# A change to a kernel

A Trainium2 kernel in Tile. Each change is traced through the code before it is run; then its result is given, and at the end why.

## The inputs

From the reference program:

~~~python
D_MODEL = 1024
BATCH = 1
SEQ = 256
DEPTH = 2
N_NSA_HEADS = 8
N_NSA_KV = 2
NSA_GROUP = N_NSA_HEADS // N_NSA_KV
N_SB_HEADS = 4
N_FOX_HEADS = 4
HEAD_DIM = D_MODEL // (N_NSA_HEADS + N_SB_HEADS + N_FOX_HEADS)
MIX_WIDTH = (N_NSA_HEADS + N_SB_HEADS + N_FOX_HEADS) * HEAD_DIM
ROPE_DIM = HEAD_DIM // 4
ROPE_THETA = 500000.0
CMP_BLOCK = 32
CMP_STRIDE = 16
CMP_HIDDEN = HEAD_DIM
SEL_BLOCK = 64
SEL_TOPK = 16
WINDOW = 512
Q_BLOCK = 128
SEL_Q_BLOCK = 32
MEM_LEN = 256
N_MEM_HEADS = 4
MEM_HEAD_DIM = 64
D_FF = 2816
CONV_WIDTH = 3
EPS = 1e-6
NSA_Q = N_NSA_HEADS * HEAD_DIM
NSA_KV = N_NSA_KV * HEAD_DIM
NSA_GATES = 3 * N_NSA_HEADS
SB_W = N_SB_HEADS * HEAD_DIM
FOX_W = N_FOX_HEADS * HEAD_DIM
IN_COLS = NSA_Q + 6 * NSA_KV + NSA_GATES + 3 * SB_W + 3 * FOX_W + N_FOX_HEADS
GRID_W = 64
CTX_LEN = 256
N_MOD = 6
DN_QK_HEADS = 8
DN_V_HEADS = 16
DN_HEAD_DIM = 128
DN_REP = DN_V_HEADS // DN_QK_HEADS
DN_KEY_W = DN_QK_HEADS * DN_HEAD_DIM
DN_CONV = 5
DN_CHUNK = 64
def setup_inputs(seed=0):
    out = dict(first_inputs(seed))
    for name, value in second_inputs(seed + 1).items():
        if name != "x":
            out[name + "_2"] = value
    return out
def setup_inputs(seed=0):
    import zlib
    import numpy as np
    out = dict(_drawn_inputs(seed))
    spreads = {}
    factors = {'norm_mix': 2.997,
     'b_forget': 3.286,
     'cmp_pe_k': 8.0,
     'norm_cross': 8.0,
     'norm_mem': 7.036,
     'conv_b': 4.113,
     'norm1_g_2': 6.154,
     'norm2_g_2': 35.747,
     'final_g_2': 7.392,
     'dn_norm_g_2': 8.0,
     'att_qn_g_2': 8.0,
     'att_kn_g_2': 8.0}
    for name, (base, spread) in spreads.items():
        noise = np.random.default_rng([zlib.crc32(name.encode()), seed]).standard_normal(out[name].shape)
        drawn = base * np.exp(spread * noise) if base else spread * noise
        out[name] = jnp.asarray(drawn.astype(out[name].dtype))
    for name, factor in factors.items():
        out[name] = (out[name] * factor).astype(out[name].dtype)
    return out
~~~

## The kernel

This version passes the check below. Parts that the changes do not touch are left out, as marked.

~~~python
import numpy as np
import concourse.bass as bass
import concourse.bacc as _bacc
import concourse.tile as tile
from concourse import mybir
from concourse._compat import with_exitstack
from concourse.bass_utils import run_bass_kernel_spmd
F32 = mybir.dt.float32
F32R = mybir.dt.float32r
I32 = mybir.dt.int32
U32 = mybir.dt.uint32
AF = mybir.ActivationFunctionType
ALU = mybir.AluOpType
AX = mybir.AxisListType
PSUM = bass.MemoryType.PSUM
DRAM = bass.MemoryType.DRAM
D = 1024
S = 256
# ... lines 19 to 43 left out
def make_consts():
# ... lines 45 to 47 left out
    base, c1, c2, c3 = {}, {}, {}, {}
# ... lines 49 to 55 left out
    for tt in range(2):
# ... lines 57 to 63 left out
    for tt in range(2):
        sl = slice(tt * 128, tt * 128 + 128)
# ... lines 66 to 88 left out
    for tt in range(2):
        sl = slice(tt * 128, tt * 128 + 128)
# ... lines 91 to 93 left out
    for nm, c in (("cst0", base), ("cst1", c1), ("cst2", c2), ("cst3", c3)):
# ... lines 95 to 112 left out
def first_layout(a):
    L = {}
    vp = VecPack()
# ... lines 116 to 124 left out
        for nm in ("k", "v"):
# ... lines 126 to 130 left out
    rows = np.concatenate([np.arange(h * 64, h * 64 + 64) for h in IDX2HEAD] + [np.arange(512, 1024)])
    c2 = [np.arange(512), np.arange(512, 1024)]
    L["w_out"] = np.concatenate([pack(a["w_out"][i][rows], c2) for i in range(2)])
    for nm in ("w_mq", "w_mk"):
# ... lines 135 to 142 left out
        for nm in ("k", "v"):
# ... lines 144 to 153 left out
def second_layout(a):
    L = {}
    vp = VecPack()
# ... lines 157 to 162 left out
    for nm, key in (("dtb", "dn_dt_bias_2"), ("alog", "dn_a_log_2")):
# ... lines 164 to 188 left out
    L["att_kn"] = a["att_kn_g_2"][0]
    L["final_g"] = a["final_g_2"]
    return L, vp.offs
class Env:
    pass
def setup(ctx, tc, aps, voffs):
    E = Env()
    E.nc, E.tc, E.a, E.voffs = tc.nc, tc, aps, voffs
    E.ctx = ctx
    nc = tc.nc
    E.cp = ctx.enter_context(tc.tile_pool(name="const", bufs=1))
    E.wp = E.ps = E.nb = E.wu = None
    E.sp = SPL
    E.cst = {}
    load_const(E, E.cp, "cst0")
    E.ones = E.cp.tile([128, 128], F32, name="ones")
    nc.vector.memset(E.ones, 1.0)
    E.eps = E.cp.tile([128, 1], F32, name="eps")
    nc.vector.memset(E.eps, EPS)
    E.ident = C(E, "ident")
    E.vec = {}
    E.evn = 0
# ... lines 211 to 214 left out
    E.cst[name] = t
def C(E, name):
    k, o, n = COFF[name]
    return E.cst[k][:, o:o + n]
def V(E, pk, name):
    o, n = E.voffs[pk][name]
    return E.vec[pk][:, o:o + n]
def load_vec(E, pool, pk):
    t = pool.tile([128, E.a[pk].shape[1]], F32, name=pk)
    E.nc.scalar.dma_start(t, E.a[pk])
    E.vec[pk] = t
def flat(ap, off, parts, width):
    return bass.AP(tensor=ap.tensor, offset=ap.offset + off, ap=[[width, parts], [1, width]])
def wtile(E, ap, off, kt, width):
    out = []
    per = max(1, E.wu // width)
    tot = kt * width
    k0 = 0
    while k0 < kt:
        n = min(per, kt - k0)
        t = E.wp.tile([128, n * width], F32, name="w", tag="w")
        src = bass.AP(tensor=ap.tensor, offset=ap.offset + off + k0 * width,
                      ap=[[tot, 128], [1, n * width]])
        E.nc.sync.dma_start(t, src)
        out += [t[:, i * width:(i + 1) * width] for i in range(n)]
        k0 += n
    return out
class phase:
    def __init__(self, E, name, wb, side=None, wu=1024, **tags):
        self.wu = wu
        self.E, self.tags, self.name, self.wb, self.side = E, tags, name, wb, side
    def __enter__(self):
        E = self.E
# ... lines 248 to 254 stand in the diff
        if self.tags:
            self.c1.__exit__(*e)
        E.ps, E.wp, E.nb, E.wu = self.old
def bank(E, tag, name):
    return E.ps.tile([128, 512], F32, name=name, tag=tag, bufs=E.nb[tag])
def acc(E, name="acc"):
    return bank(E, "acc", name)
def pst(E, name="ps"):
    return bank(E, "ps", name)
def mm(E, out, lhsT, rhs, start, stop):
    E.nc.tensor.matmul(out, lhsT=lhsT, rhs=rhs, start=start, stop=stop)
def evac(E, out, in_):
    E.evn += 1
    if E.evn % 2:
        E.nc.scalar.copy(out, in_)
    else:
        E.nc.vector.tensor_copy(out, in_)
# ... lines 272 to 284 left out
def rstd(E, pool, x, n, w, name):
    nc = E.nc
    ss = pool.tile([128, n], F32, name=name + "ss", tag="ss")
    for t in range(n):
        sq = pool.tile([128, w], F32, name=name + "sq", tag="sq")
        nc.scalar.activation(sq, x[t], AF.Square, accum_out=ss[:, t:t + 1])
    return rsqrt(E, pool, ss, 1.0 / w, "rs")
def norm_T(E, pool, x, gain, name, shift=None, tag=None, side=None):
    hT = pool.tile([128, 8, 256], F32, name=name, tag=tag or "hT")
    with E.tc.tile_pool(name=name + "n", bufs=1, side=side) as tmp:
        norm_T_(E, tmp, x, gain, name, shift, hT)
    return hT
def norm_T_(E, pool, x, gain, name, shift, hT):
# ... lines 298 to 300 left out
    for t in range(2):
        y = pool.tile([128, D], F32, name=name + "xn", tag="xn", bufs=2)
        nc.vector.tensor_scalar(y, x[t], r[:, t:t + 1], None, op0=ALU.mult)
        xn.append(y)
    for c in range(8):
        if c % 2 == 0:
            p = pst(E)
        o = (c % 2) * 256
        for t in range(2):
            nc.tensor.transpose(p[:, o + t * 128:o + t * 128 + 128], xn[t][:, c * 128:c * 128 + 128], E.ident)
        if shift is None:
# ... lines 312 to 315 left out
        else:
            if c % 2:
                nc.vector.tensor_scalar(hT[:, c], p[:, o:o + 256], gain[:, c:c + 1], shift[:, c:c + 1],
                                        op0=ALU.mult, op1=ALU.add)
            else:
                nc.scalar.activation(hT[:, c], p[:, o:o + 256], AF.Identity, scale=gain[:, c:c + 1],
                                     bias=shift[:, c:c + 1])
def lin_rows(E, hT, w, width, fn):
    kt = len(w)
    p = [acc(E) for _ in range(2)]
    for k in range(kt):
        for tt in range(2):
            mm(E, p[tt][:, :width], hT[:, k, tt * 128:tt * 128 + 128], w[k], k == 0, k == kt - 1)
    for tt in range(2):
        fn(tt, p[tt][:, :width])
def lin_cols(E, hT, ap, off, nt, fn):
    for t in range(nt):
        w = wtile(E, ap, off + t * D * 128, 8, 128)
        o = acc(E)[:, 0:256]
        for k in range(8):
            mm(E, o, w[k], hT[:, k], k == 0, k == 7)
        fn(t, o)
def split(E, P, src, i):
    nc = E.nc
    n = src.shape[-1]
    h = P.tile([128, 512], F32R, name="sh", tag="h")[:, :n]
    l = P.tile([128, 512], F32R, name="sl", tag="l")[:, :n]
    hi, lo = E.sp[i % len(E.sp)]
    if hi:
        nc.vector.tensor_copy(h, src)
    else:
        nc.scalar.copy(h, src)
# ... lines 348 to 357 stand in the diff
            nc.vector.tensor_copy(hi, hT[:, k])
        else:
            nc.scalar.copy(hi, hT[:, k])
        eng = nc.vector if k % 2 else nc.gpsimd
        eng.tensor_tensor(out=lo, in0=hT[:, k], in1=hi.bitcast(F32), op=ALU.subtract)
    return xs
def lin_rows_split(E, P, xs, w, width, fn):
    p = [acc(E) for _ in range(2)]
    for k in range(len(w)):
        h, l = split(E, P, w[k], k)
        for tt in range(2):
            for q, (o, wp) in enumerate(((0, h), (0, l), (256, h))):
                mm(E, p[tt][:, :width], xs[:, k, o + tt * 128:o + tt * 128 + 128], wp[:, :width], k == 0 and q == 0,
                   k == len(w) - 1 and q == 2)
    for tt in range(2):
        fn(tt, p[tt][:, :width])
def lin_cols_split(E, P, xs, ap, off, nt, fn, tag="acc"):
    nc = E.nc
    for t in range(nt):
        p = bank(E, tag, "acs")
        ws = wtile(E, ap, off + t * D * 128, 2, 512)
        for o in (0, 4):
            h, l = split(E, P, ws[o // 4], o // 4)
            for k in range(4):
                c = slice(k * 128, k * 128 + 128)
                mm(E, p, h[:, c], xs[:, o + k], o + k == 0, False)
                mm(E, p[:, 0:256], l[:, c], xs[:, o + k, 0:256], False, o + k == 7)
        s = P.tile([128, 256], F32, name="ssum", tag="s", bufs=2)
        nc.scalar.copy(s, p[:, 256:512])
        nc.vector.tensor_tensor(out=s, in0=p[:, 0:256], in1=s, op=ALU.add)
        fn(t, s)
def softmax_pair(E, pool, logits, causal, rowbias, scale, wts, pv):
# ... lines 390 to 393 left out
    S_ = [pst(E, "S"), pst(E, "S")]
    for tt in range(2):
        for g in range(2):
            o, kl = seg[tt]
            logits(tt, g, S_[g][:, o:o + kl], kl)
    for g in range(2):
        s = S_[g]
        if rowbias is not None:
# ... lines 402 to 404 left out
        if causal:
            d = bass.AP(tensor=s.tensor, offset=s.offset, ap=[list(s.ap[0]), [256, 2], [1, 128]])
            nc.vector.tensor_tensor(out=d, in0=d, in1=C(E, "causal")[:, None, :].to_broadcast([128, 2, 128]),
                                    op=ALU.add)
        m = pool.tile([128, 2], F32, name="mx", tag="mx", bufs=4)
        p = pool.tile([128, 512], F32, name="P", tag="P", bufs=2)
        sm = pool.tile([128, 2], F32, name="sm", tag="sm", bufs=4)
        if not causal:
            nc.vector.tensor_reduce(out=m, in_=s.rearrange("p (t k) -> p t k", t=2), axis=AX.X, op=ALU.max, negate=True)
        for tt in range(2):
# ... lines 415 to 419 left out
        for tt in range(2):
            o, kl = seg[tt]
            nc.scalar.activation(p[:, o:o + kl], s[:, o:o + kl], AF.Exp, bias=m[:, tt:tt + 1], scale=scale,
                                 accum_out=sm[:, tt:tt + 1])
        nc.vector.reciprocal(sm, sm)
        for tt in range(2):
# ... lines 426 to 432 left out
        for src, dst in blocks:
            nc.tensor.transpose(t[:, dst:dst + 128], p[:, src:src + 128], E.ident)
        pt = pool.tile([128, 512], F32, name="PT", tag="PT", bufs=2)
# ... lines 436 to 443 left out
def first_layer(E, i, x, memT_d):
    nc, tc, a = E.nc, E.tc, E.a
    vec = lambda n: V(E, "vec1", n)
    NI = 1024 * 2844
    ctx_pools = []
    with tc.tile_pool(name=f"fl{i}", bufs=1) as P1:
        hT = norm_T(E, P1, x, vec(f"norm_mix{i}"), "hmix")
        ch = [len(c) for c in in_chunks()]
        offs = np.concatenate([[0], np.cumsum(ch)]) * 1024 + i * NI
        oT = P1.tile([128, 8, 256], F32, name="oT")
# ... lines 454 to 456 left out
        gs = P1.tile([128, 2, 24], F32, name="gs")
        PQc = tc.tile_pool(name=f"fq{i}", bufs=1)
        PQ = PQc.__enter__()
# ... lines 460 to 476 left out
        for kv in range(2):
# ... lines 478 to 485 left out
        for tt in range(2):
# ... lines 487 to 517 left out
        kb = PQ.tile([128, 2, 16, 30], F32, name="kb")
        hid_ps = acc(E, "hid")
        for kv, nm in enumerate("kv"):
            pe = vec(f"pe_{nm}{i}")
            for g in range(2):
                src = kd[:, 2 * kv + g]
# ... lines 524 to 543 left out
        P2, WK = P2c.__enter__(), WKc.__enter__()
        ptc = P2.tile([120, 256], F32, name="ptc")
        pT = pst(E)
        for tt in range(2):
# ... lines 548 to 550 left out
            s = WK.tile([128, 8, 15], F32, name="cs")
# ... lines 552 to 566 left out
        for j in range(4):
            o = acc(E, "o")[:, :256]
            mm(E, o, vbd[:, 2 * j:2 * j + 2].rearrange("p h d -> p (h d)"), ptc, True, False)
            for br in range(2):
                kt = qkT[:, 4 + br]
                def logits(tt, g, out, kl):
                    mm(E, out, qkT[g * 64:g * 64 + 64, j, tt * 128:tt * 128 + 128],
                       kt[g * 64:g * 64 + 64, 0:kl], True, True)
# ... lines 575 to 589 left out
        for tt in range(2):
# ... lines 591 to 605 left out
        for tt in range(2):
            nc.tensor.transpose(p2[:4, tt * 128:tt * 128 + 128], cc[:, tt], E.ident)
        nc.vector.tensor_copy(cT, p2[:4, 0:256])
        for pr in range(2):
            o = acc(E, "o")[:, :256]
            Z, L, AT = [], [], []
            for g in range(2):
# ... lines 613 to 623 left out
                nm = C(E, "nstrictT")
# ... lines 625 to 641 left out
        for pr in range(2):
            o = acc(E, "o")[:, :256]
            def logits(tt, g, out, kl):
                hh = 2 * pr + g
                mm(E, out, sT[g * 64:g * 64 + 64, 4 + pr, tt * 128:tt * 128 + 128],
                   sT[g * 64:g * 64 + 64, 6 + pr, 0:kl], True, False)
                mm(E, out, C(E, "nsel")[:4, hh * 128:hh * 128 + 128], cT[:, 0:kl], False, True)
# ... lines 649 to 656 left out
        for n in range(2):
            w = wtile(E, a["w_out"], i * D * D + n * D * 512, 8, 512)
            def fo(tt, p):
# ... lines 660 to 662 left out
    with tc.tile_pool(name=f"fc{i}", bufs=1) as P1, tc.tile_pool(name=f"fcw{i}", bufs=2) as WK:
# ... lines 664 to 672 left out
        hT = norm_T(E, P1, x, vec(f"norm_cross{i}"), "hcr")
        qT = P1.tile([128, 2, 256], F32, name="qT")
        lin_cols(E, hT, a["w_mq"], i * D * 256, 2, lambda t, p: evac(E, qT[:, t], p))
        oT = P1.tile([128, 2, 256], F32, name="oTc")
        for pr in range(2):
            o = acc(E, "o")[:, :256]
            def logits(tt, g, out, kl):
                mm(E, out, qT[g * 64:g * 64 + 64, pr, tt * 128:tt * 128 + 128], kmT[g * 64:g * 64 + 64, pr], True, True)
# ... lines 681 to 692 left out
    with tc.tile_pool(name=f"ff{i}", bufs=1) as P1, tc.tile_pool(name=f"ffw{i}", bufs=3) as WK, \
            tc.tile_pool(name=f"ffs{i}", bufs=FB) as PU:
        hT = norm_T(E, P1, x, vec(f"norm_ffn{i}"), "hff")
# ... lines 696 to 743 left out
def bcast_row(E, pool, ap, n, name):
    t = pool.tile([128, n], F32, name=name)
    E.nc.scalar.dma_start(t, bass.AP(tensor=ap.tensor, offset=ap.offset, ap=[[0, 128], [1, n]]))
    return t
# ... lines 748 to 752 left out
def load_rows(E, pool, ap, name):
    x = []
    for t in range(2):
        xt = pool.tile([128, D], F32, name=f"{name}{t}")
        E.nc.scalar.dma_start(xt, ap[t * 128:t * 128 + 128])
        x.append(xt)
    return x
def first_block(E, pool, dram):
    nc, tc, a = E.nc, E.tc, E.a
    x = load_rows(E, pool, a["x"], "x")
    with tc.tile_pool(name="fb", bufs=1) as PB:
# ... lines 764 to 766 left out
        with tc.tile_pool(name="mem", bufs=1) as PM:
# ... lines 768 to 786 left out
        with tc.tile_pool(name="ffn", bufs=1) as PF:
# ... lines 788 to 790 left out
def ada(E, i, t=None, chunks=range(12), side=None):
# ... lines 792 to 795 left out
    with E.tc.tile_pool(name=f"ada{i}{chunks[0]}", bufs=1, side=side) as P:
# ... lines 797 to 810 left out
def ada_gain(E, t, par, st, g, name):
    nc = E.nc
    o = E.cp.tile([128, 8], F32, name=name)
    nc.vector.scalar_tensor_tensor(out=o, in0=t[:, (par + 1) * 8:(par + 2) * 8, st], scalar=1.0, in1=g,
                                   op0=ALU.add, op1=ALU.mult)
    sh = E.cp.tile([128, 8], F32, name=name + "s")
    nc.vector.tensor_copy(sh, t[:, par * 8:par * 8 + 8, st])
    return o, sh
def ada_row(E, pool, t, par, st, name):
    row = pool.tile([128, D], F32, name=name)
    for h in range(2):
        p = pst(E)
        for c in range(4):
            col = t[:, par * 8 + h * 4 + c, st:st + 1]
            mm(E, p[:, c * 128:c * 128 + 128], col.to_broadcast([128, 128]), E.ident, True, True)
        evac(E, row[:, h * 512:h * 512 + 512], p)
    return row
CH_TILE = (0, 1, 1, 0)
POS = (0, 2, 3, 1)
def dn_gates(E, P1, hT, side=None):
    nc, tc, a = E.nc, E.tc, E.a
    vec = lambda n: V(E, "vec2", n)
    G_ = Env()
    for n in ("beta", "nbeta", "bdec", "neG", "eGs", "g", "G"):
        setattr(G_, n, P1.tile([128, 4, 16], F32, name=n))
    G_.egl = P1.tile([128, 4, 2, 16], F32, name="egl")
    beta, g, G = G_.beta, G_.g, G_.G
    with tc.tile_pool(name="dng", bufs=1, side=side) as PA:
# ... lines 839 to 894 left out
        self.E, self.name, self.side, self.tags = E, name, side, tags
    def __enter__(self):
        E = self.E
        self.old = E.ps, E.nb
        self.c = E.tc.tile_pool(name=self.name, bufs=1, space=PSUM, side=self.side)
        E.ps, E.nb = self.c.__enter__(), self.tags
    def __exit__(self, *e):
        self.c.__exit__(*e)
        self.E.ps, self.E.nb = self.old
def deltanet(E, x, A, B, gate, St_d, fresh, nm, side=None):
    nc, tc = E.nc, E.tc
    with tc.tile_pool(name=nm + "p", bufs=1, side=side) as P1:
        load_const(E, P1, "cst2")
        hT = norm_T(E, P1, x, A, "hdn", shift=B, side=side)
        with tc.tile_pool(name=nm + "s", bufs=1, side=side) as PS, tc.tile_pool(name=nm + "w", bufs=2, side=side) as WK, \
# ... lines 910 to 912 left out
def dn_groups(E, P1, x, gate, St_d, fresh, hT, PG, PS, WK, PD, side):
    nc, tc, a = E.nc, E.tc, E.a
    vec = lambda n: V(E, "vec2", n)
# ... lines 916 to 918 left out
        krow = PG.tile([128, 2, 4, 128], F32, name="krow")
# ... lines 920 to 958 left out
                    rows = krow[:, ti] if kind else WK.tile([128, 4, 128], F32, name="qrow", bufs=1)
# ... lines 960 to 993 left out
    def mats(gi, kq, qkT, N):
# ... lines 995 to 1030 left out
        R = PS.tile([128, 32, 32], F32, name="R", tag="t4", bufs=3)
# ... lines 1032 to 1076 left out
    def scan(gi, kq, krow, vrow, qkT, Rc):
# ... lines 1078 to 1082 left out
        for s in range(4):
            ti, sg = CH_TILE[s], s // 2
            zero = fresh and s == 0
            last = s == 3 and not fresh
            for qh in range(4):
# ... lines 1088 to 1090 left out
                X = vrow[:, ti, hs]
                if not zero:
                    kqb = bank(E, "kq", "kq")
                    X = WK.tile([128, 2, 128], F32, name="X")
# ... lines 1095 to 1159 left out
    def output(gi, ob, sz):
        for tt in range(2):
            for hg in range(2):
                o = ob[:, tt, hg * 4:hg * 4 + 4]
                r = rstd(E, WK, [o[:, e] for e in range(4)], 4, 128, "on")
                pt = pst(E)
# ... lines 1166 to 1169 left out
                for j, c in enumerate(((3, 0), (2, 1))[tt]):
                    sl = (slice(None), slice(hg * 4, hg * 4 + 4), slice(c * 64, c * 64 + 64))
                    nc.vector.scalar_tensor_tensor(out=sz[sl], in0=pv[:, :, j * 64:j * 64 + 64], scalar=vec("dng"),
                                                   in1=sz[sl], op0=ALU.mult, op1=ALU.mult)
        for n in range(2):
            w = wtile(E, a["dn_w_out"], (n * 2 + gi) * D * 512, 8, 512)
            def fo(tt, p):
                y = WK.tile([128, 512], F32, name="yo", bufs=1)
                nc.vector.tensor_tensor(out=y, in0=p, in1=g1[:, n * 512:n * 512 + 512], op=ALU.mult)
                sl = x[tt][:, n * 512:n * 512 + 512]
                nc.gpsimd.tensor_tensor(out=sl, in0=sl, in1=y, op=ALU.add)
            lin_rows(E, sz, w, 512, fo)
    G_ = dn_gates(E, P1, hT, side)
# ... lines 1183 to 1191 left out
    g1 = gate()
# ... lines 1193 to 1197 left out
def peer_route(E, P, WK, i, lin, order=(0, 1)):
# ... lines 1199 to 1208 left out
        for tt in order:
# ... lines 1210 to 1224 left out
    for tt in order:
# ... lines 1226 to 1229 left out
        for h in range(8):
# ... lines 1231 to 1233 left out
            c1 = cand[:, h]
            nc.vector.max(out=best[:, h, 0:8], in_=c1)
            nc.vector.max_index(out=pos[:, h, 0:8], in_max=best[:, h, 0:8], in_values=c1)
            c2 = WK.tile([128, 256], F32, name="c2")
# ... lines 1238 to 1241 left out
        for c in range(2):
# ... lines 1243 to 1258 left out
            nc.vector.tensor_reduce(out=r.rearrange("p h a -> p (h a)"), in_=cand.rearrange("p h (a b) -> p (h a) b", a=16),
                                    axis=AX.X, op=ALU.add)
# ... lines 1261 to 1268 left out
        sm = WK.tile([128, 8], F32, name="gsm")
# ... lines 1270 to 1273 left out
def peer_prep(E, P, i, x, A, B, h_d, rt, nm, side=None):
    nc, tc = E.nc, E.tc
    hT = norm_T(E, P, x, A, "hp", shift=B, side=side)
# ... lines 1277 to 1284 left out
    with tc.tile_pool(name=nm + "w", bufs=2, side=side) as WK:
        for t, (idx, gate, _) in enumerate(peer_route(E, P, WK, i, lambda *z: lin_cols(E, hT, *z))):
            nc.gpsimd.tensor_copy(rt[t][0], idx)
            nc.gpsimd.tensor_copy(rt[t][1], gate.rearrange("p h a -> p (h a)"))
def gather_dot(E, P, R, ix, gt, h_d, c):
# ... lines 1290 to 1292 left out
    for k in range(128):
# ... lines 1294 to 1296 left out
        nc.vector.scalar_tensor_tensor(out=g, in0=g, scalar=1.0, in1=h, op0=ALU.mult, op1=ALU.mult,
                                       accum_out=c[:, k:k + 1])
# ... lines 1299 to 1312 left out
class Dense:
    def __init__(self, E, P, i, xs):
        self.E, self.i, self.xs = E, i, xs
        self.sl = P.tile([128, 3, 256], F32, name="sl")
        self.iota = P.tile([128, 128], F32, name="iota")
        E.nc.gpsimd.iota(self.iota, pattern=[[1, 128]], base=0, channel_multiplier=0,
                         allow_small_or_imprecise_dtypes=True)
    def prep(self, P, PU, nm):
        E, nc, tc = self.E, self.E.nc, self.E.tc
        with tc.tile_pool(name=nm + "w", bufs=2) as WK:
            fl = lambda t: t.rearrange("p h a -> p (h a)")
            lin = lambda *z: lin_cols_split(E, PU, self.xs, *z, tag="y")
            for t, (idx, gate, idf) in enumerate(peer_route(E, P, WK, self.i, lin)):
                p = pst(E)
                for j, src in enumerate((idf[0], idf[1], gate)):
                    nc.tensor.transpose(p[:, j * 128:j * 128 + 128], fl(src), E.ident)
                nc.scalar.copy(self.sl[:, :, t * 128:t * 128 + 128], p[:, 0:384].rearrange("p (j t) -> p j t", j=3))
    def g(self, c):
        return self.G[c // 64][:, c % 64]
    def up(self, c, PU, n):
        E, nc, a = self.E, self.E.nc, self.E.a
        p = bank(E, "y", "au")
        for o in (0, 4):
            ut = E.wp.tile([128, 512], F32, name="ut", tag="w")
            nc.sync.dma_start(ut, a["peer_ut"][self.i, c, :, o:o + 4].rearrange("p k e -> p (k e)"))
            h, l = split(E, PU, ut, o // 4)
            for k in range(4):
                e = slice(k * 128, k * 128 + 128)
                mm(E, p, h[:, e], self.xs[:, o + k], o + k == 0, False)
                mm(E, p[:, 0:256], l[:, e], self.xs[:, o + k, 0:256], False, o + k == 7)
        g = self.g(c)
        cf = PU.tile([128, 256], F32, name="cf", tag="cf", bufs=2)
        nc.scalar.copy(cf, p[:, 256:512])
# ... lines 1346 to 1351 left out
    def spread(self, WK, t, n):
        E, nc = self.E, self.E.nc
        L = WK.tile([128, 4, 128], F32, name="ohl", bufs=OB)
        R = WK.tile([128, 4, 128], F32, name="ohr", bufs=OB)
        col = lambda j: self.sl[:, j, t:t + 4, None].to_broadcast([128, 4, 128])
        for j in range(4):
            nc.scalar.activation(L[:, j], self.iota, AF.Abs, bias=self.sl[:, 1, t + j:t + j + 1], scale=-1.0)
        nc.scalar.activation(L, L, AF.Relu, scale=-1.0, bias=1.0)
        nc.vector.tensor_tensor(out=R, in0=self.iota[:, None, :].to_broadcast([128, 4, 128]), in1=col(0),
                                op=ALU.is_equal)
        nc.gpsimd.tensor_tensor(out=R, in0=R, in1=col(2), op=ALU.mult)
        p = bank(E, "gp", "gp")
# ... lines 1364 to 1366 left out
        for h in range(2):
# ... lines 1368 to 1370 left out
            if m:
                nc.vector.tensor_tensor(out=g[:, :, 0:m], in0=ph[:, :, 0:m], in1=g[:, :, 0:m], op=ALU.mult)
            if m < 64:
                nc.scalar.copy(g[:, :, m:64], ph[:, :, m:64])
    def up_spread(self, PU, WK):
        for c in range(N0):
            self.up(c, PU, 0)
        c = N0
        for t in range(0, 256, 4):
            self.spread(WK, t, c)
            if t % (4 * GR) == 4 * GR - 4:
                self.up(c, PU, t + 4)
# ... lines 1383 to 1392 stand in the diff
            nc.vector.tensor_tensor(out=gs[:, 1], in0=g, in1=gs[:, 0].bitcast(F32), op=ALU.subtract)
            r = self.i * 16384 + c * 128
            for n in range(2):
                vt = E.wp.tile([128, 512], F32, name="vt", tag="w")
                nc.sync.dma_start(vt, a["peer_v"][r:r + 128, n * 512:n * 512 + 512])
                h, l = split(E, PV, vt, n)
# ... lines 1399 to 1405 stand in the diff
            for n in range(2):
                cs = slice(n * 512, n * 512 + 512)
                o = WK.tile([128, 512], F32, name="yo", tag="h")
                nc.vector.tensor_tensor(out=o, in0=self.y[t][n], in1=g2[:, cs], op=ALU.mult)
                nc.vector.tensor_tensor(out=x[t][:, cs], in0=x[t][:, cs], in1=o, op=ALU.add)
def peer_in(E, x, A, B, nm):
    Pc = E.tc.tile_pool(name=nm + "s", bufs=1, side="right")
    P = Pc.__enter__()
# ... lines 1414 to 1420 stand in the diff
        PUc = tc.tile_pool(name=nm + "u", bufs=HB, side="right")
        PU = PUc.__enter__()
        M = Dense(E, PW, i, xs)
        with tc.tile_pool(name=nm + "G", bufs=1) as PG:
            M.G = [PG.tile([128, 64, 256], F32, name="G0")]
            with tc.tile_pool(name=nm + "r", bufs=1) as P:
                sp, E.sp = E.sp, SPQ
                M.prep(P, PU, nm)
                E.sp = sp
            if bg is not None:
                z = PW.tile([128, 1], F32, name="z")
                nc.vector.tensor_scalar(z, M.sl[:, 0, 255:256], 0.0, 0.0, op0=ALU.is_ge, op1=ALU.mult)
            with tc.tile_pool(name=nm + "H", bufs=1) as PH:
                M.G.append(PH.tile([128, 64, 256], F32, name="G1"))
                with tc.tile_pool(name=nm + "k", bufs=2) as WK:
                    M.up_spread(PU, WK)
# ... lines 1437 to 1448 stand in the diff
FB = 4
SPL, SPF = ((0, 0), (1, 1)), ((0, 0), (0, 1))
# ... lines 1451 to 1523 stand in the diff
                t = pst(E)
# ... lines 1525 to 1542 stand in the diff
    nc.gpsimd.memset(E.cs, 0.0)
    nc.scalar.activation(E.cs[:, :, 0], V(E, "vec2", "c"), AF.Silu)
    nc.scalar.activation(E.cs[:, :, 1], V(E, "vec2", "cc"), AF.Silu)
@with_exitstack
def build(ctx, tc, aps, out, voffs):
    E = setup(ctx, tc, aps, voffs)
    nc, a = E.nc, aps
    vec = lambda n: V(E, "vec2", n)
    load_vec(E, E.cp, "vec2")
    second_cond(E)
    dram = ctx.enter_context(tc.tile_pool(name="spill", bufs=1, space=DRAM))
    St_d = dram.tile([128, 4096], F32, name="St_d")
    xc_d, hc_d, yc_d, x_d = (dram.tile([256, D], F32, name=n) for n in ("xc_d", "hc_d", "yc_d", "x_d"))
# ... lines 1556 to 1559 left out
    DNB = dict(acc=2, ps=3, kq=1, tx=1, su=1)
    with tc.tile_pool(name="ctxp", bufs=1, side="right") as PC, phase(E, "pc", 4, side="right", **DNB), \
            tc.tile_pool(name="stc", bufs=1, side="right") as PS:
        xc = load_rows(E, PC, a["ctx"], "xc")
        m0 = ada(E, 0, None, range(4), side="right")
        A, B = ada_gain(E, m0, 0, 1, vec("n10"), "a1c")
        def gate():
            ada(E, 0, m0, range(4, 12), side="right")
            return ada_row(E, PS, m0, 2, 1, "g1c")
        deltanet(E, xc, A, B, gate, St_d, True, "dc", side="right")
        store(xc_d, xc)
    PBc = tc.tile_pool(name="bg", bufs=1, side="right")
    PB = PBc.__enter__()
    rt = [(PB.tile([128, 128], I32, name=f"ix{t}"), PB.tile([128, 128], F32, name=f"gt{t}")) for t in range(2)]
    with phase(E, "pq", 4, side="right", acc=1, ps=1), tc.tile_pool(name="cp", bufs=1, side="right") as P:
        A, B = ada_gain(E, m0, 3, 1, vec("n20"), "a2c")
        peer_prep(E, P, 0, load_rows(E, P, xc_d, "xcl"), A, B, hc_d, rt, "pc", side="right")
    with tc.tile_pool(name="xres", bufs=1) as PX:
        E.sp = SPF
        with phase(E, "pf", 8, acc=2, ps=4):
            x = first_block(E, PX, dram)
        E.sp = SPL
        with tc.tile_pool(name="ga", bufs=GA, side="right") as R:
            c = [PB.tile([128, 128], F32, name=f"co{t}") for t in range(2)]
            gather_dot(E, PB, R, *rt[0], hc_d[0:128], c[0])
            gather_sum(E, PB, R, rt[0][0], c[0], yc_d[0:128])
            gather_dot(E, PB, R, *rt[1], hc_d[128:256], c[1])
            nc.sync.dma_start(ix_d, rt[1][0])
            nc.sync.dma_start(co_d, c[1])
        PBc.__exit__(None, None, None)
        A, B = ada_gain(E, m0, 0, 0, vec("n10"), "a1l")
        with phase(E, "pl", 4, **DNB), tc.tile_pool(name="stl", bufs=1) as PS:
            m1 = []
            def gate():
                m1.append(ada(E, 1))
                return ada_row(E, PS, m0, 2, 0, "g1l")
            deltanet(E, x, A, B, gate, St_d, False, "dl")
        m1 = m1[0]
        A, B = ada_gain(E, m0, 3, 0, vec("n20"), "a2l0")
        pi = peer_in(E, x, A, B, "p0")
        store(x_d, x)
    def bg(R, z):
        ix, c = R.tile([128, 128], I32, name="ixl", bufs=1), R.tile([128, 128], F32, name="col", bufs=1)
        nc.sync.dma_start(ix, ix_d)
        nc.sync.dma_start(c, co_d)
# ... lines 1605 to 1631 stand in the diff
        gf = bcast_row(E, P, a["final_g"], D, "gf")
        final_norm(E, P, x, gf, "fin")
        for t in range(2):
            nc.sync.dma_start(out[t * 128:t * 128 + 128], x[t])
def kernel(**inputs):
    a = {k: np.asarray(v) for k, v in inputs.items()}
    L, vo = {}, {}
    l1, vo["vec1"] = first_layout(a)
    l2, vo["vec2"] = second_layout(a)
    L.update(l1)
    L.update(l2)
    L.update(CONSTS)
    nc = _bacc.Bacc("TRN2", target_bir_lowering=False, num_devices=1)
# ... lines 1645 to 1650 left out
    out = nc.dram_tensor("out_0_dram", (S, D), F32, kind="ExternalOutput").ap()
# ... lines 1652 to 1654 left out
    return r.results[0]["out_0_dram"].reshape(1, S, D)
~~~

## The check

Each version is built for the chip and then run in the instruction-level simulator with its race detector on. The run must end, and the outputs must be finite and agree with the reference within bounds. A version can fail by a data race, a semaphore race, a deadlock, NaN or inf, wrong values, a read of memory that it has not written, or a refusal by the build. The simulator fills memory that was never written with NaN and refuses most reads of bytes that still belong to an earlier tile. Tile gives a tile its slot at its first write; tiles of one tag take their slots in the order in which the code first writes them, while other ready work may be reordered; a deadlock over slots is found when the kernel is built. The race detector takes semaphore waits and drains, with what follows from them, as order. Queue order serves between TensorE's matmuls and transposes, except in the row-tile case below; on another engine it does not order a compute instruction's write after an earlier compute instruction's read, whatever the distance. It also counts as data races, when nothing orders them, two engines on one PSUM bank and 32-partition quadrant, reads included; two matmuls from different row tiles of one tiling mode into one bank and quadrant; and two Pool instructions in which different Q7 cores both read or both write the same 16 partitions, the cores being counted from each operand's start partition. A wait on an engine's compute instruction covers its earlier compute instructions. Most reads of SBUF or PSUM bytes last written under another tensor's name are refused, padding included.

## Change 1, to the kernel above

~~~diff
--- before.py
+++ after.py
@@ -248,7 +248,9 @@
         self.old = (E.ps, E.wp, E.nb, E.wu)
         self.c1 = E.tc.tile_pool(name=self.name + "ps", bufs=1, space=PSUM, side=self.side)
         self.c2 = E.tc.tile_pool(name=self.name + "wt", bufs=self.wb, side=self.side)
-        E.ps, E.wp, E.nb, E.wu = (self.c1.__enter__() if self.tags else None), self.c2.__enter__(), self.tags, self.wu
+        E.wp, E.wu = self.c2.__enter__(), self.wu
+        if self.tags:
+            E.ps, E.nb = self.c1.__enter__(), self.tags
     def __exit__(self, *e):
         E = self.E
         self.c2.__exit__(*e)
@@ -348,10 +350,11 @@
     eng = nc.vector if lo else nc.gpsimd
     eng.tensor_tensor(out=l, in0=src, in1=h.bitcast(F32), op=ALU.subtract)
     return h, l
-def split_x(E, P, hT, name):
+def split_x(E, P, hT, name, xs=None):
     nc = E.nc
     n = hT.shape[1]
-    xs = P.tile([128, n, 512], F32R, name=name)
+    if xs is None:
+        xs = P.tile([128, n, 512], F32R, name=name)
     for k in range(n):
         hi, lo = xs[:, k, 0:256], xs[:, k, 256:512]
         if k % 2:
@@ -1383,10 +1386,12 @@
                 c += 1
         for c in range(c, 128):
             self.up(c, PU, 256)
-    def down(self, PV):
+    def down(self, PV, cs, first, last):
         E, nc, a = self.E, self.E.nc, self.E.a
-        self.y = y = [[bank(E, "y", "y") for _ in range(2)] for _ in range(2)]
-        for c in range(128):
+        if first == cs[0]:
+            self.y = [[bank(E, "y", "y") for _ in range(2)] for _ in range(2)]
+        y = self.y
+        for c in cs:
             g = self.g(c)
             gs = PV.tile([128, 2, 256], F32R, name="gs", bufs=4)
             nc.scalar.copy(gs[:, 0], g)
@@ -1399,7 +1404,7 @@
                 for t in range(2):
                     for gp, vp in ((0, h), (0, l), (1, h)):
                         mm(E, y[t][n], gs[:, gp, t * 128:t * 128 + 128], vp,
-                           c == 0 and gp == 0 and vp is h, c == 127 and gp == 1)
+                           c == first and gp == 0 and vp is h, c == last and gp == 1)
     def finish(self, WK, x, g2):
         nc = self.E.nc
         for t in range(2):
@@ -1414,7 +1419,7 @@
     with phase(E, nm + "q", 1, ps=4), E.tc.tile_pool(name=nm + "l", bufs=1) as PL:
         xs = split_x(E, P, norm_T(E, PL, x, A, "hp", shift=B), "xs")
     return Pc, xs
-def lat_peer(E, i, Pc, xs, g2f, nm, out, bg=None):
+def lat_peer(E, i, Pc, xs, g2f, nm, out, bg=None, mid=None):
     nc, tc = E.nc, E.tc
     with phase(E, nm, UB, wu=512, **DPS), tc.tile_pool(name=nm + "x", bufs=1) as PW, \
             tc.tile_pool(name=nm + "b", bufs=GB) as PB:
@@ -1437,12 +1442,17 @@
                 PUc.__exit__(None, None, None)
                 Pc.__exit__(None, None, None)
                 x = out()
-                with tc.tile_pool(name=nm + "v", bufs=VB, side="right") as PV, \
-                        tc.tile_pool(name=nm + "e", bufs=1, side="right") as PE:
-                    M.down(PV)
-                    M.finish(PV, x, g2f(PE))
-        if bg is not None:
-            bg(PB, z)
+                PVc = tc.tile_pool(name=nm + "v", bufs=VB, side="right")
+                PV = PVc.__enter__()
+                M.down(PV, range(64, 128), 64, 63)
+                if bg is not None:
+                    bg(PB, z)
+            if mid is not None:
+                mid()
+            with tc.tile_pool(name=nm + "e", bufs=1) as PE:
+                M.down(PV, range(64), 64, 63)
+                M.finish(PV, x, g2f(PE))
+            PVc.__exit__(None, None, None)
     return x
 SPQ = ((0, 0), (0, 0))
 SPLIT_FFN = (True, True)
@@ -1451,73 +1461,125 @@
 UB, HB, VB, OB, N0, GR, GB = 5, 5, 5, 2, 56, 1, 2
 GA = 6
 DPS = dict(acc=1, ps=1, gp=2, y=4)
-def head_norm_rope(E, WK, src, nh, g, tt, rope, dst):
+def rope_gain(E, P, tt, g, name):
     nc = E.nc
-    sq = WK.tile([128, nh, 128], F32, name="hsq")
-    ss = WK.tile([128, nh], F32, name="hss")
-    nc.vector.tensor_tensor(out=sq, in0=src, in1=src, op=ALU.mult)
-    nc.vector.tensor_reduce(out=ss, in_=sq, axis=AX.X, op=ALU.add)
+    c = P.tile([128, 128], F32, name=f"{name}c{tt}")
+    s = P.tile([128, 128], F32, name=f"{name}s{tt}")
+    nc.gpsimd.tensor_tensor(out=c, in0=C(E, f"ac{tt}"), in1=g, op=ALU.mult)
+    two = lambda t: t.rearrange("p (d two) -> p d two", two=2)
+    for o in range(2):
+        nc.gpsimd.tensor_tensor(out=two(s)[:, :, o], in0=two(C(E, f"as{tt}"))[:, :, o], in1=two(g)[:, :, 1 - o],
+                                op=ALU.mult)
+    return c, s
+def head_norm(E, WK, src, nh, dst):
+    nc = E.nc
+    ss = WK.tile([128, 2, nh], F32, name="hss")
+    rows = []
+    for tt in range(2):
+        r = WK.tile([128, nh, 128], F32, name="hrw")
+        nc.scalar.copy(r.rearrange("p h d -> p (h d)"), src[tt])
+        for h in range(nh):
+            q = WK.tile([128, 128], F32, name="hsq")
+            nc.scalar.activation(q, r[:, h], AF.Square, accum_out=ss[:, tt, h:h + 1])
+        rows.append(r)
     ss = rsqrt(E, WK, ss, 1.0 / 128, "hn")
+    for tt in range(2):
+        dst(tt, rows[tt], ss[:, tt])
+def head_rope(E, WK, rows, r, nh, gcs):
+    nc = E.nc
+    gc, gs = gcs
+    y = WK.tile([128, nh, 128], F32, name="hry")
+    sw = WK.tile([128, nh, 128], F32, name="hsw")
+    nc.vector.tensor_tensor(out=y, in0=rows, in1=gc[:, None, :].to_broadcast([128, nh, 128]), op=ALU.mult)
+    s4 = lambda t: t.rearrange("p h (d two) -> p h d two", two=2)
+    sn = gs.rearrange("p (d two) -> p d two", two=2)
+    for o in range(2):
+        nc.gpsimd.tensor_tensor(out=s4(sw)[:, :, :, o], in0=s4(rows)[:, :, :, 1 - o],
+                                in1=sn[:, None, :, o].to_broadcast([128, nh, 64]), op=ALU.mult)
+    nc.vector.tensor_tensor(out=y, in0=y, in1=sw, op=ALU.add)
+    nc.vector.tensor_tensor(out=y, in0=y, in1=r[:, :, None].to_broadcast([128, nh, 128]), op=ALU.mult)
+    return y
+def heads_T(E, y, nh, dst):
+    pt = pst(E)
     for h in range(nh):
-        nc.vector.scalar_tensor_tensor(out=sq[:, h], in0=src[:, h], scalar=ss[:, h:h + 1], in1=g,
-                                       op0=ALU.mult, op1=ALU.mult)
-    if not rope:
-        nc.gpsimd.tensor_copy(dst, sq)
-        return
-    b3 = lambda n: C(E, n)[:, None, :].to_broadcast([128, nh, 128])
-    nc.vector.tensor_tensor(out=dst, in0=sq, in1=b3(f"ac{tt}"), op=ALU.mult)
-    sw = WK.tile([128, nh, 128], F32, name="hsw")
-    s4 = lambda t: t.rearrange("p h (d two) -> p h d two", two=2)
-    sn = C(E, f"as{tt}").rearrange("p (d two) -> p d two", two=2)
-    for o in range(2):
-        nc.gpsimd.tensor_tensor(out=s4(sw)[:, :, :, o], in0=s4(sq)[:, :, :, 1 - o],
-                                in1=sn[:, None, :, o].to_broadcast([128, nh, 64]), op=ALU.mult)
-    nc.vector.tensor_tensor(out=dst, in0=dst, in1=sw, op=ALU.add)
-def att_kv(E, P, WK, hT, kT, v, kb0, kn, rope):
-    nc = E.nc
-    w = wtile(E, E.a["att_w_in"], 2 * D * 512, 8, 512)
-    def f(tt, p):
-        k = WK.tile([128, 2, 128], F32, name="krow")
-        evac(E, v[:, kb0 + tt], p[:, 256:512])
-        kr = WK.tile([128, 2, 128], F32, name="kraw")
-        nc.scalar.copy(kr.rearrange("p h d -> p (h d)"), p[:, 0:256])
-        head_norm_rope(E, WK, kr, 2, kn, tt, rope, k)
-        pt = pst(E)
-        for g in range(2):
-            nc.tensor.transpose(pt[:, g * 128:g * 128 + 128], k[:, g], E.ident)
-        evac(E, kT[:, :, (kb0 + tt) * 128:(kb0 + tt) * 128 + 128], pt[:, 0:256].rearrange("p (g t) -> p g t", g=2))
-    lin_rows(E, hT, w, 512, f)
-def attention(E, xl, Al, Bl, hcT, g1, kT, v, kn, qn):
+        E.nc.tensor.transpose(pt[:, h * 128:h * 128 + 128], y[:, h], E.ident)
+    evac(E, dst, pt[:, :nh * 128].rearrange("p (h t) -> p h t", h=nh))
+def ctx_keys(E, PK, g2, A, B, xc_d, yc_d, kn):
+    nc, tc = E.nc, E.tc
+    kT = PK.tile([128, 2, 256], F32, name="kTc")
+    v = PK.tile([128, 2, 256], F32, name="vc")
+    with tc.tile_pool(name="ck", bufs=1) as P1, phase(E, "ckp", 4):
+        with tc.tile_pool(name="cx", bufs=1) as PX:
+            xc = load_rows(E, PX, xc_d, "xcr")
+            yc = load_rows(E, PX, yc_d, "ycr")
+            g2 = g2(PX)
+            for t in range(2):
+                nc.gpsimd.tensor_tensor(out=yc[t], in0=yc[t], in1=g2, op=ALU.mult)
+                nc.gpsimd.tensor_tensor(out=xc[t], in0=xc[t], in1=yc[t], op=ALU.add)
+            hT = norm_T(E, P1, xc, A, "hc", shift=B)
+        w = wtile(E, E.a["att_w_in"], 2 * D * 512, 8, 512)
+        p = [bank(E, "gp", "kv") for _ in range(2)]
+        for k in range(8):
+            for tt in range(2):
+                mm(E, p[tt], hT[:, k, tt * 128:tt * 128 + 128], w[k], k == 0, k == 7)
+        for tt in range(2):
+            evac(E, v[:, tt], p[tt][:, 256:512])
+        def dst(tt, rows, r):
+            for h in range(2):
+                nc.vector.scalar_tensor_tensor(out=rows[:, h], in0=rows[:, h], scalar=r[:, h:h + 1], in1=kn,
+                                               op0=ALU.mult, op1=ALU.mult)
+            heads_T(E, rows, 2, kT[:, :, tt * 128:tt * 128 + 128])
+        head_norm(E, P1, [q[:, 0:256] for q in p], 2, dst)
+    return kT, v
+def attention(E, xl, A, B, g1, kc, vc):
     nc, tc, a = E.nc, E.tc, E.a
-    with tc.tile_pool(name="atp", bufs=1) as P, tc.tile_pool(name="atw", bufs=2) as WK:
-        hT = norm_T(E, P, xl, Al, "hat", shift=Bl)
-        att_kv(E, P, WK, hT, kT, v, 2, kn, True)
+    with tc.tile_pool(name="atp", bufs=1) as P, tc.tile_pool(name="atw", bufs=2) as WK, \
+            tc.tile_pool(name="ats", bufs=4) as PU:
+        xs = P.tile([128, 8, 512], F32R, name="xs")
+        kT = P.tile([128, 2, 256], F32, name="kTl")
+        v = P.tile([128, 2, 256], F32, name="vl")
         qT = P.tile([128, 8, 256], F32, name="qT")
+        with tc.tile_pool(name="ath", bufs=1) as PH:
+            hT = norm_T(E, PH, xl, A, "hat", shift=B)
+            split_x(E, P, hT, "xs", xs)
+        def rows(n, nh, gcs, dst):
+            w = wtile(E, a["att_w_in"], n * D * 512, 8, 512)
+            p = []
+            lin_rows_split(E, PU, xs, w, 512, lambda tt, q: p.append(q))
+            if n == 2:
+                for tt in range(2):
+                    evac(E, v[:, tt], p[tt][:, 256:512])
+            head_norm(E, WK, [q[:, 0:nh * 128] for q in p], nh,
+                      lambda tt, x, r: heads_T(E, head_rope(E, WK, x, r, nh, gcs[tt]), nh,
+                                               dst[:, :, tt * 128:tt * 128 + 128]))
+        rows(2, 2, E.kg, kT)
         for n in range(2):
-            w = wtile(E, a["att_w_in"], n * D * 512, 8, 512)
-            def f(tt, p):
-                qr = WK.tile([128, 4, 128], F32, name="qraw")
-                evac(E, qr.rearrange("p h d -> p (h d)"), p)
-                q = WK.tile([128, 4, 128], F32, name="qrow")
-                head_norm_rope(E, WK, qr, 4, qn, tt, True, q)
-                pt = pst(E)
-                for h in range(4):
-                    nc.tensor.transpose(pt[:, h * 128:h * 128 + 128], q[:, h], E.ident)
-                evac(E, qT[:, n * 4:n * 4 + 4, tt * 128:tt * 128 + 128], pt.rearrange("p (h t) -> p h t", h=4))
-            lin_rows(E, hT, w, 512, f)
-        oT = P.tile([128, 8, 256], F32, name="oT")
+            rows(n, 4, E.qg, qT[:, n * 4:n * 4 + 4])
+        os = P.tile([128, 8, 512], F32R, name="xs")
         sc = 128.0 ** -0.5
+        def logits(h):
+            S_ = []
+            for tt in range(2):
+                s = bank(E, "S", "S")
+                q = qT[:, h, tt * 128:tt * 128 + 128]
+                mm(E, s[:, 0:256], q, kc[:, h // 4], True, True)
+                mm(E, s[:, 256:512], q, kT[:, h // 4], True, True)
+                S_.append(s)
+            return S_
+        nxt = logits(0)
         for h in range(8):
             g = h // 4
+            S_ = nxt
+            if h < 7:
+                nxt = logits(h + 1)
             pt = WK.tile([128, 4, 256], F32, name="apt")
             for tt in range(2):
-                s = acc(E, "S")
-                mm(E, s, qT[:, h, tt * 128:tt * 128 + 128], kT[:, g], True, True)
-                m = WK.tile([128, 1], F32, name="am")
+                s = S_[tt]
+                m = WK.tile([128, 1], F32, name="am", bufs=4)
                 nc.vector.tensor_reduce(out=m, in_=s, axis=AX.X, op=ALU.max, negate=True)
                 nc.vector.tensor_scalar(m, m, sc, None, op0=ALU.mult)
-                p = WK.tile([128, 512], F32, name="ap")
-                sm = WK.tile([128, 1], F32, name="asm")
+                p = WK.tile([128, 512], F32, name="ap", bufs=4)
+                sm = WK.tile([128, 1], F32, name="asm", bufs=4)
                 nc.scalar.activation(p, s, AF.Exp, bias=m, scale=sc, accum_out=sm)
                 nc.vector.reciprocal(sm, sm)
                 nc.vector.tensor_scalar(p, p, sm, None, op0=ALU.mult)
@@ -1525,18 +1587,19 @@
                 for kb in range(4):
                     nc.tensor.transpose(t[:, kb * 128:kb * 128 + 128], p[:, kb * 128:kb * 128 + 128], E.ident)
                 evac(E, pt[:, :, tt * 128:tt * 128 + 128], t.rearrange("p (k q) -> p k q", k=4))
-            o = acc(E, "o")
+            o = acc(E, "o")[:, 0:256]
             for kb in range(4):
-                mm(E, o[:, 0:256], v[:, kb, g * 128:g * 128 + 128], pt[:, kb], kb == 0, kb == 3)
-            evac(E, oT[:, h], o[:, 0:256])
+                mm(E, o, (vc, v)[kb // 2][:, kb % 2, g * 128:g * 128 + 128], pt[:, kb], kb == 0, kb == 3)
+            nc.scalar.copy(os[:, h, 0:256], o)
+            nc.vector.tensor_tensor(out=os[:, h, 256:512], in0=o, in1=os[:, h, 0:256].bitcast(F32), op=ALU.subtract)
         for n in range(2):
             w = wtile(E, a["att_w_out"], n * D * 512, 8, 512)
             def fo(tt, p):
                 y = WK.tile([128, 512], F32, name="yo")
                 sl = xl[tt][:, n * 512:n * 512 + 512]
                 nc.vector.tensor_tensor(out=y, in0=p, in1=g1[:, n * 512:n * 512 + 512], op=ALU.mult)
-                nc.gpsimd.tensor_tensor(out=sl, in0=sl, in1=y, op=ALU.add)
-            lin_rows(E, oT, w, 512, fo)
+                nc.vector.tensor_tensor(out=sl, in0=sl, in1=y, op=ALU.add)
+            lin_rows_split(E, PU, os, w, 512, fo)
 def second_cond(E):
     nc = E.nc
     E.cs = E.cp.tile([128, 8, 32], F32, name="cs")
@@ -1605,27 +1668,27 @@
         ixz = R.tile([128, 128], I32, name="ixz", bufs=1)
         nc.vector.tensor_scalar(ixz, ix, z, None, op0=ALU.add)
         gather_sum(E, R, R, ixz, c, yc_d[128:256])
-    x = lat_peer(E, 0, *pi, lambda P: ada_row(E, P, m0, 5, 0, "g2l"), "p0",
-                 lambda: load_rows(E, ctx.enter_context(tc.tile_pool(name="xlast", bufs=1, side="right")), x_d, "x1"), bg)
-    with tc.tile_pool(name="attk", bufs=1) as PA, phase(E, "pz", 8, acc=4, ps=4):
+    A, B = ada_gain(E, m1, 0, 1, vec("n11"), "a1c1")
+    Al, Bl = ada_gain(E, m1, 0, 0, vec("n11"), "a1l1")
+    x, att = [], []
+    def rows():
+        x.extend(load_rows(E, ctx.enter_context(tc.tile_pool(name="xlast", bufs=1, side="right")), x_d, "x1"))
+        att.append(tc.tile_pool(name="attk", bufs=1, side="right"))
+        att.append(att[0].__enter__())
+        return x
+    def keys():
+        with tc.tile_pool(name="ckn", bufs=1) as P:
+            att.extend(ctx_keys(E, att[1], lambda P: ada_row(E, P, m0, 5, 1, "g2c"), A, B, xc_d, yc_d,
+                                bcast_row(E, P, a["att_kn"], 128, "kn")))
+    lat_peer(E, 0, *pi, lambda P: ada_row(E, P, m0, 5, 0, "g2l"), "p0", rows, bg, keys)
+    with tc.tile_pool(name="attg", bufs=1) as PA, phase(E, "pz", 8, S=4, acc=2, ps=2):
         load_const(E, PA, "cst3")
-        kT = PA.tile([128, 2, 512], F32, name="kT")
-        v = PA.tile([128, 4, 256], F32, name="v")
-        kn = bcast_row(E, PA, a["att_kn"], 128, "kn")
-        qn = bcast_row(E, PA, a["att_qn"], 128, "qn")
-        A, B = ada_gain(E, m1, 0, 1, vec("n11"), "a1c1")
-        with tc.tile_pool(name="ck", bufs=1, side="right") as P1, tc.tile_pool(name="ckw", bufs=1, side="right") as WK:
-            xc = load_rows(E, P1, xc_d, "xcr")
-            yc = load_rows(E, P1, yc_d, "ycr")
-            g2 = ada_row(E, P1, m0, 5, 1, "g2c")
-            for t in range(2):
-                nc.gpsimd.tensor_tensor(out=yc[t], in0=yc[t], in1=g2, op=ALU.mult)
-                nc.gpsimd.tensor_tensor(out=xc[t], in0=xc[t], in1=yc[t], op=ALU.add)
-            hc = norm_T(E, P1, xc, A, "hc", shift=B, side="right")
-            att_kv(E, P1, WK, hc, kT, v, 0, kn, False)
-        A, B = ada_gain(E, m1, 0, 0, vec("n11"), "a1l1")
+        for n in ("q", "k"):
+            g = bcast_row(E, PA, a[f"att_{n}n"], 128, n + "n")
+            setattr(E, n + "g", [rope_gain(E, PA, tt, g, n) for tt in range(2)])
         g1 = ada_row(E, PA, m1, 2, 0, "g1l1")
-        attention(E, x, A, B, None, g1, kT, v, kn, qn)
+        attention(E, x, Al, Bl, g1, *att[2:])
+    att[0].__exit__(None, None, None)
     A, B = ada_gain(E, m1, 3, 0, vec("n21"), "a2l1")
     lat_peer(E, 1, *peer_in(E, x, A, B, "p1"), lambda P: ada_row(E, P, m1, 5, 0, "g2l"), "p1", lambda: x)
     with tc.tile_pool(name="fin", bufs=1) as P:
~~~

### Trace

1. The diff in order, without judgement.
   - `phase.__enter__`: the weight pool opens first; the PSUM pool opens, and `E.ps, E.nb` change, only when tags are given.
   - `split_x`: takes an optional destination `xs`.
   - `Dense.down`: takes a chunk range `cs` plus `first` and `last`; `self.y` (four `y` banks) is made when `first == cs[0]`.
   - `lat_peer`: chunks 64..127 and `bg` run inside pool `H`, then `mid()`, then chunks 0..63; pool `v` is opened and closed by hand; pool `e` moves from the right side to the left.
   - `head_norm_rope` and `att_kv` give way to `rope_gain`, `head_norm`, `head_rope`, `heads_T` and `ctx_keys`. Pool tags touched include `hss`, `hrw`, `hsq`, `hry`, `hsw`; PSUM tags `gp`, `ps`.
   - `attention`: split float32r projections, keys and values in two halves, PSUM tag `S` with 4 banks, `os` under the name `xs`, final residual add on VectorE.
   - `build`: `rows` opens `xlast` and `attk` on the right; `keys` calls `ctx_keys` as `mid`; phase `pz` has S=4, acc=2, ps=2.

2. `phase`. Entry is now `wt` then `ps`; exit stays `c2` then `c1`. Does this break nesting? One pool is SBUF and the other PSUM, and right-side pools such as `PUc` are already closed while left-side ones stay open, so closing order counts per region. An untagged phase (`"ckp"`) keeps the enclosing `E.ps` and `E.nb`, here acc=1, ps=1, gp=2, y=4. `__exit__` restores all four from `self.old`.

3. `down`. First call: cs = 64..127, first = 64, last = 63. `first == cs[0]` holds, so four `y` banks are made. At c=64, `c == first and gp == 0 and vp is h` starts each bank; c=65 accumulates; c=127 does not stop, as last is 63. Second call: cs[0] = 0, so `self.y` is kept; c=0 accumulates and c=63 stops with gp=1. Each bank has one start and 128 chunks. `g(c)` reads `G[1]` in the first call, inside pool `H`, and `G[0]` in the second, inside pool `G`. Both are alive when read.

4. Do other matmuls disturb the open `y` groups during `mid`? `ctx_keys` uses two `gp` banks and `pst`, which has its own single bank; DPS totals 8. The PSUM page says a start clears only its own bank's bits, so the four open sums are untouched.

5. `lat_peer` pools on the right: `xlast`, `attk`, then `v`. `PVc` closes before `att[0]` does. The right side gains `attk` of 2 × 2 KiB and loses `e`, one row of 4 KiB, while `H` is open, so that moment is equal. `mid` runs after `H` gives back 64 KiB. `yc_d[128:256]` is written by `bg`, which is traced before `keys` reads it.

6. `ctx_keys`, weights: wu = 1024, width 512, so per = 2 and eight k-tiles need four `w` tiles; the phase has 4 buffers. All four can be live. The 16 matmuls fill the two `gp` banks. This closes.

7. `ctx_keys`, the norm: `head_norm(E, P1, [q[:, 0:256] for q in p], 2, dst)`. `P1` is `tc.tile_pool(name="ck", bufs=1)`. Inside `head_norm` the loop runs `r = WK.tile([128, nh, 128], F32, name="hrw")` for tt = 0 and tt = 1, with neither `tag=` nor `bufs=`. Do both tiles fit at once? Tiles of one name share the pool's `bufs` slots. That names are what separates them is visible in `load_rows`, which keeps two tiles of variable `xt` live in one-buffer pools by naming them `f"{name}{t}"`. Here the name is `hrw` both times, so there is one slot.

8. Running it by hand.
   - tt=0: `nc.scalar.copy` first writes rows[0] and takes the only `hrw` slot. Two Squares read it into `ss[:, 0, 0:2]`.
   - tt=1: `nc.scalar.copy` would first write rows[1]. It needs the slot, which is free only after every accessor of rows[0] is done.
   - After the loop: `rsqrt(E, WK, ss, ...)` takes the whole `[128, 2, 2]` tile, including `ss[:, 1]`, which the tt=1 Squares write.
   - Then `dst(0, rows[0], ss[:, 0])` scales rows[0] in place with that result, and `heads_T` transposes rows[0].
   
   The cycle is: copy into rows[1] waits for the release of rows[0]; that waits for `dst(0)`; that waits for `rsqrt`; that waits for the Squares of rows[1]; those wait for the copy into rows[1].

9. Can anything break that cycle? The body of `rsqrt` is left out, but its argument is the full `ss`, and its single result is indexed for both tt only after the loop. Reordering cannot help: every instruction in the cycle is bound by data or by the slot. `hsq` also has one slot, but each `q` is dead after its Square, so it turns over. `hss` is made once per call. The fault is therefore `hrw` alone, and it is met when slots are assigned during the build.

10. The same function in `attention` gets `WK` = `atw` with bufs=2, so its two `hrw` tiles coexist; the next `rows(...)` call takes slots as the previous call's `dst` releases them. `hry` and `hsw` turn over in the same two-buffer pool.

11. `attention`, the rest. `os` shares tag `xs` in a one-buffer pool. The last read of `xs` is in `rows(1, ...)`; the first write of `os` is after head 0, and nothing reading `xs` depends on `os`. `S` tiles: logits(0) and logits(1) take four, and head 0's two are read by max and Exp before logits(2) needs them. `(vc, v)[kb // 2][:, kb % 2, ...]` gives vc for kb 0 and 1, v for 2 and 3, matching the logits columns 0:256 and 256:512. The acc pair per projection is released after its evacuations. `os[:, h, 256:512]` is formed on VectorE with one PSUM input and one SBUF input, which the PSUM page permits.

12. `rope_gain` runs on GpSimd with SBUF operands only; `head_rope`'s GpSimd products also read SBUF rows, not PSUM. `E.kg` and `E.qg` are set before `attention` is called.

13. Weighing. The single-slot `hrw` in `ck` is a closed wait on every schedule and stops the build's scheduling before any value, race or NaN could show. A refusal for space would be the only rival at build; the printed sums give no sign of it. The omitted `rsqrt` handling a 3-D `ss` is a lesser doubt. The forecast is a deadlock over the slot of tag `hrw`.

Verdict before the run: it deadlocks (chance of passing: 4 in 100).

### Result

The version deadlocked.

~~~text
DeadlockException: Deadlock detected!
Tile hrw_27372 (needed by I-27373, InstTensorCopy from kernel.py::1480) is waiting for a slot of tag 'hrw' (without tag= or offset=, a tile's tag is its name) of pool 'ck' (bufs=1); all of that tag's slots are held by hrw_27366.
Tile sh_29347 (needed by I-29349, InstTensorCopy from kernel.py::349) is waiting for a slot of tag 'h' of pool 'ats' (bufs=4); all of that tag's slots are held by sh_29307, sh_29317, sh_29327, sh_29337.
Tile w_29583 (needed by I-29584, InstDMACopy from kernel.py::238) is waiting for a slot of tag 'w' (without tag= or offset=, a tile's tag is its name) of pool 'pzwt' (bufs=8); all of that tag's slots are held by w_29301, w_29303, w_29433, w_29435, w_29437, w_29439, w_29579, w_29581.
If the tiles on a line above must be live at the same time, raise bufs= for their tag or give some of them another tag.
  line 1715, in kernel: with tile.TileContext(nc, schedule_with_timeline_sim=True) as tc:
~~~

## Trying a fix

Steps 7 to 9 found this fault: hrw_27372 waits for the one slot in pool 'ck', held by hrw_27366. The 'ats' and 'pzwt' waits are likely downstream. Two slots requested in head_norm suffice; 'atw' already has two, so only 'ck' grows.

~~~diff
--- before.py
+++ after.py
@@ -1477,5 +1477,5 @@
     rows = []
     for tt in range(2):
-        r = WK.tile([128, nh, 128], F32, name="hrw")
+        r = WK.tile([128, nh, 128], F32, name="hrw", bufs=2)
         nc.scalar.copy(r.rearrange("p h d -> p (h d)"), src[tt])
         for h in range(nh):
~~~

Both row tiles of ctx_keys can now live until dst, so rsqrt gets all of ss and the wait opens. In 'ck' one more tile of 2 × 128 float32 costs 1 KiB per partition, after pool H has returned 64 KiB. The 'h' and 'w' waits should clear once ctx_keys gives back its memory. The remaining risk is a fault in attention or the divided down pass that the deadlock hid. Chance of passing: 86 in 100.

The patched version passed the check.

The run confirms the cure: with a second `hrw` slot the build ends and the check passes; the version was not run on a chip. It gives up no overlap and no part of the change, for 1 KiB more per partition in `ck`. That the waits in `ats` and `pzwt` went with it, with their sizes unchanged, bears out "likely downstream", without tracing either chain.

## Why change 1 failed

A tile without `tag=` takes its name as tag, and the tiles of one tag share its slots; those that must be live together need as many. The failing message states this rule. Before the change `head_norm_rope` took one `tt` per call and held no list of tiles across both, so these lines never needed two at once.

On a chip. The build stops while the instructions are being ordered, so no program exists and nothing reaches a chip.

The trace in hindsight. Steps 7 and 8 decided it and hold: one slot in `ck`, two tiles held by `rows`, and the join through `ss`. Step 10's count for `atw` also stands, as the repair leaves that pool at two slots. Steps 8 and 9 rested on `rsqrt`, whose body is left out; the message and the passing one-line repair bear the reading out. The doubts of step 13, space at build and a 3-D `ss`, are settled by the patched version, which passes with both unchanged but for the extra slot. The further waits on `sh` and `w` were not forecast; they are likely consequences.

To carry over. When code keeps several tiles of one tag for later use, for example in a list across a loop, count those that must be alive at the same time against that tag's slots in each pool that any caller passes in. The slots are the `bufs=` of the tile call, or else the `bufs` of the pool.
